# A change to a kernel

A Trainium2 kernel in raw Bass. Each change is traced through the code before it is run; then its result is given, and at the end why.

## The inputs

From the reference program:

~~~python
D_MODEL = 1024
BATCH = 1
SEQ = 512
DEPTH = 2
N_MIXERS = 2
EPS = 1e-6
SSM_EXPAND = 2
SSM_D_INNER = SSM_EXPAND * D_MODEL
SSM_HEAD_DIM = 64
SSM_HEADS = SSM_D_INNER // SSM_HEAD_DIM
SSM_GROUPS = 8
SSM_HEADS_PER_GROUP = SSM_HEADS // SSM_GROUPS
SSM_STATE = 128
SSM_CONV = 4
SSM_CHUNK = 128
SSM_BC_DIM = SSM_GROUPS * SSM_STATE
SSM_CONV_DIM = SSM_D_INNER + 2 * SSM_BC_DIM
SSM_IN_DIM = SSM_D_INNER + SSM_CONV_DIM + SSM_HEADS
ATT_HEAD_DIM = 64
ATT_Q_HEADS = D_MODEL // ATT_HEAD_DIM
ATT_KV_HEADS = 4
ATT_GQA = ATT_Q_HEADS // ATT_KV_HEADS
ATT_WIDTH = ATT_Q_HEADS * ATT_HEAD_DIM
ATT_KV_WIDTH = ATT_KV_HEADS * ATT_HEAD_DIM
ATT_IN_DIM = 2 * ATT_WIDTH + 2 * ATT_KV_WIDTH
WINDOW = 128
ATT_BLOCK = 128
ROPE_THETA = 500000.0
ROPE_DIM = ATT_HEAD_DIM // 4
N_SSM_LAYERS = (DEPTH + 1) // 2
N_ATT_LAYERS = DEPTH // 2
CHUNK = 64
D_CONV = D_MODEL // 2
N_CONV_GROUPS = 4
CONV_WIDTH = 31
D_POOL = D_MODEL // 2
POOL_WINDOWS = (2, 4, 8, 16)
HG_HEADS = 8
HG_DV = HG_DK
def setup_inputs(seed=0):
    out = dict(first_inputs(seed))
    for name, value in second_inputs(seed + 1).items():
        if name != "x":
            out[name + "_2"] = value
    return out
def setup_inputs(seed=0):
    import zlib
    import numpy as np
    out = dict(_drawn_inputs(seed))
    spreads = {}
    factors = {'att_sinks': 6.453,
     'cp_dw_b_2': 8.0,
     'cp_ln_g_2': 3.464,
     'cp_ln_b_2': 8.0,
     'cp_pool_scale_2': 2.769,
     'hg_gn_g_2': 3.843}
    for name, (base, spread) in spreads.items():
        noise = np.random.default_rng([zlib.crc32(name.encode()), seed]).standard_normal(out[name].shape)
        drawn = base * np.exp(spread * noise) if base else spread * noise
        out[name] = __import__('jax').numpy.asarray(drawn.astype(out[name].dtype))
    for name, factor in factors.items():
        out[name] = (out[name] * factor).astype(out[name].dtype)
    return out
~~~

## The kernel

This version passes the check below. Parts that the changes do not touch are left out, as marked.

~~~python
from contextlib import ExitStack
import concourse.bass as bass
import numpy as np
from concourse import mybir
ALU = mybir.AluOpType
ACT = mybir.ActivationFunctionType
AX = mybir.AxisListType
F32 = mybir.dt.float32
F32R = mybir.dt.float32r
I32 = mybir.dt.int32
U32 = mybir.dt.uint32
P = 128
L = 512
D = 1024
KT = D // P
NCH = L // P
EPS = 1e-6
SI = 2048
# ... lines 19 to 21 left out
HD = 64
SB0, SC0, SDT0 = 2 * SI, 2 * SI + 1024, 2 * SI + 2048
TAPS = 4
KVH = 4
CW = 31
# ... lines 27 to 32 left out
HP = P // 2
DFF = 2816
FT = DFF // P
UC = 256
LEAD = {"ssm": 2, "att": 2, "cp": 2, "up0": 1, "hg": 1, "up1": 1}
HALVES = 4
# ... lines 39 to 47 left out
P_CONVW, P_DW = 0, 128
P_PRE, P_POST, P_CONVB, P_GATE, P_MIX, P_FFN, P_FINAL, P_GN = 256, 272, 288, 320, 336, 352, 368, 376
P_DWB, P_LNG, P_LNB, P_PSC, P_LB, P_SKIP = 384, 388, 392, 396, 400, 416
# ... lines 51 to 84 left out
        self.tiles, self.first, self.last = tiles, first, last
        self.cols = max(c + n for c, _, n in pieces)
def plan(w):
    units, phases = [], {}
    state = {"tile": 0}
    def add(name, weight, columns, shares):
        u0, t0 = len(units), state["tile"]
# ... lines 92 to 96 left out
        lo, hi, a, b = phases.get(name, (u0, None, t0, None))
        phases[name] = (lo, len(units), a, state["tile"])
# ... lines 99 to 133 left out
def build(nc, x, positions, pre_norm, post_norm, ssm_w_in, ssm_conv_w, ssm_conv_b, ssm_dt_bias,
# ... lines 135 to 138 left out
    units, phases = plan({
        "ssm_in": ssm_w_in[0], "ssm_out": ssm_w_out[0], "att_in": att_w_in[0], "att_out": att_w_out[0],
        "cp_in": cp_w_in[0], "cp_out": cp_w_out[0], "hg_in": hg_w_in[0], "hg_out": hg_w_out[0],
        "w1": [ffn_w1[0], ffn_w1[1]], "w3": [ffn_w3[0], ffn_w3[1]], "w2": [ffn_w2[0], ffn_w2[1]]})
# ... lines 143 to 148 left out
    def tiles_of(name):
        return range(phases[name][2], phases[name][3])
# ... lines 151 to 153 left out
        first = range(u0, u0 + LEAD.get(name, 0))
# ... lines 155 to 161 left out
    def end_of(name):
        return unit_end[phases[name][1] - 1]
    split0, n = {}, 0
    for name, count in (("pre0", KT), ("y", 16), ("pre1", KT), ("att", KT), ("pre2", KT), ("cp", KT),
# ... lines 166 to 173 stand in the diff
        def sem(name):
            return ctx.enter_context(nc.semaphore(name))
        cst = sb("cst", [P, C_N])
        ones = sb("ones", [P, P])
        prm = sb("prm", [P, 4 * P])
        eps_col = sb("eps_col", [P, 1])
        xT = sb("xT", [P, KT, L])
        hh_at = nc.sbuf_base() if callable(nc.sbuf_base) else nc.sbuf_base
        hh = sb("hh", [P, KT, L], F32R)
        hl = sb("hl", [P, KT, L], F32R)
# ... lines 184 to 186 left out
        sq = sb("sq", [P, 2, L])
        val = sb("val", [P, 2, L])
        root = sb("root", [P, L])
        rstd = sb("rstd", [P, L])
        sqsum = sb("sqsum", [P, L])
# ... lines 192 to 197 left out
            def take(self, name, shape, dt=F32):
                size = 4
                for d in shape[1:]:
                    size *= d
                t = nc.alloc_sbuf_tensor_at(name, shape, dt, offset=a0 + self.at)
                self.at += -(-size // 32) * 32
                assert self.at <= arena_bytes, (name, self.at)
                return t
        ident = cst[:, C_ID:C_ID + P]
        R = Region()
# ... lines 208 to 210 left out
        R = Region()
# ... lines 212 to 227 left out
        R = Region(after_y - 12 * 2048)
        dtmp = [R.take(f"m_dt{i}", [SH, L]) for i in range(10)]
        acs = R.take("m_acs", [SH, L])
        hcol = R.take("m_hcol", [SH, 4])
# ... lines 232 to 238 stand in the diff
        yo_a = nc.alloc_sbuf_tensor_at("a_yo", [P, KT, L], F32, offset=a0 + R.at)
# ... lines 240 to 244 left out
        kd = R.take("a_kd", [P, 2, 2, L])
# ... lines 246 to 253 left out
        R = Region(2048)
        trig = [R.take(f"a_trig{i}", [P, L]) for i in range(3)]
        R = Region()
# ... lines 257 to 264 left out
        ub = R.take("c_u", [P, 4, 16 + L])
# ... lines 266 to 271 left out
        R = Region()
        gh = R.take("f_h", [P, FT, L], F32R)
        gl = R.take("f_l", [P, FT, L], F32R)
        rows_out = nc.alloc_sbuf_tensor_at("rows_out", [P, NCH, D], F32, offset=hh_at)
        R = Region()
        hoh = R.take("h_oh", [P, KT, L], F32R)
# ... lines 278 to 282 left out
        hg = R.take("h_g", [P, 3, L])
        XL = R.take("h_x", [P, 3, L])
        SM = R.take("h_sm", [P, 2, L])
# ... lines 286 to 292 left out
        gp = [ctx.enter_context(nc.psum_tensor(f"gp{i}", [P, L], F32)) for i in range(4)]
        mp = [ctx.enter_context(nc.psum_tensor(f"mp{i}", [P, L], F32)) for i in range(4)]
# ... lines 295 to 299 left out
        gemm_part = sem("gemm_part")
        bank_read = [sem(f"bank_read{i}") for i in range(4)]
        value_ready, hi_ready, split_done = sem("value_ready"), sem("hi_ready"), sem("split_done")
        sq_ready, sq_added, sum_ready, rstd_ready = (sem(s) for s in ("sq_ready", "sq_added", "sum_ready", "rstd_ready"))
# ... lines 304 to 317 left out
        bc_ready, e_ready, seg_ready, dec_ready, gc_ready = (sem(s) for s in (
# ... lines 319 to 325 stand in the diff
        s_ready, s_read, m_ready, p_ready, pn_ready, pt_turned, pt_copied, pv_done = (sem(s) for s in (
# ... lines 327 to 347 left out
        def tile_whole(eng, t):
            eng.wait_ge(gemm_part, part_end[t])
        def tile_taken(eng, t):
            eng.wait_ge(bank_read[t % 4], t // 4 + 1)
        def out_tile(name, k):
            return phases[name][2] + k
        in_names = ["ssm", "att", "cp", "up0", "hg", "up1"]
        out_names = ["ssm_out", "att_out", "cp_out", "down0", "hg_out", "down1"]
# ... lines 356 to 362 left out
        norm_cols = (P_PRE, P_PRE + KT, P_MIX, P_FFN, P_MIX + KT, P_FFN + KT, P_FINAL)
# ... lines 364 to 396 left out
        def _(sp):
# ... lines 398 to 402 left out
            for q, (u, i) in enumerate(halves):
# ... lines 404 to 415 left out
                dst = stage[:, s, 0:(kb - ka) * un.cols].rearrange("p (k n) -> p k n", k=kb - ka)
                for c, n0, w in un.pieces:
                    src = un.w[(un.k0 + ka) * P:(un.k0 + kb) * P, n0:n0 + w].rearrange("(k p) n -> p k n", p=P)
                    sp.dma_start(dst[:, :, c:c + w], src).then_inc(landed[s], 16)
            for c in range(NCH):
                sp.wait_ge(odd_ready if c % 2 else even_ready, c // 2 + 1)
# ... lines 422 to 431 stand in the diff
            return dp[:, g, :] if g < 2 else sig[:, g - 2, :]
        @block.gpsimd
        def _(pool):
            count = [0] * HALVES
            for q, (u, i) in enumerate(halves):
                un, s = units[u], q % HALVES
# ... lines 438 to 448 left out
                if q < EARLY:
                    pool.wait_ge(hi_done, q + 1)
                    pool.tensor_tensor(wl[:, s, part], stage[:, s, part], wh[:, s, part].bitcast(F32),
                                       ALU.subtract).then_inc(early_split, 1)
                    continue
                pool.tensor_scalar(wl[:, s, part], stage[:, s, part], -1.0, 1.0, ALU.mult,
# ... lines 455 to 466 stand in the diff
                q = place[u, half]
# ... lines 468 to 472 left out
            def weights_at(u, k):
                un, half = units[u], int(k >= units[u].kt // 2)
# ... lines 475 to 486 stand in the diff
                            weights_whole(u, k // (KT // 2))
                        for m, t in enumerate(units[u].tiles):
                            if k == 0 and t >= 4:
                                pe.wait_ge(bank_read[t % 4], t // 4)
                            cols = slice(m * P, (m + 1) * P)
                            bank = gp[t % 4]
                            pe.matmul(bank[:, :], wvh[:, cols], hi(k), start=(k == 0), stop=False)
                            pe.matmul(bank[:, :], wvl[:, cols], hi(k), start=False, stop=False)
                            mm = pe.matmul(bank[:, :], wvh[:, cols], lo(k), start=False, stop=(k == KT - 1))
                            if k == KT // 2 - 1 and t == units[u].tiles[-1]:
# ... lines 497 to 503 stand in the diff
                for u in range(u0 + lead, u1):
                    un = units[u]
                    for m, t in enumerate(un.tiles):
                        bank = gp[t % 4]
                        if m == 0:
# ... lines 509 to 514 stand in the diff
                                if m == 0:
                                    weights_whole(u, 1)
                            kk = un.k0 + k
                            if t == t0:
                                pe.wait_ge(split_done, split(kk) + 1)
                            cols = slice(m * P, (m + 1) * P)
                            start = un.first and k == 0
                            stop = un.last and k == un.kt - 1
                            wvh, wvl = weights_at(u, k)
                            pe.matmul(bank[:, :], wvh[:, cols], hi(kk), start=start, stop=False)
                            pe.matmul(bank[:, :], wvl[:, cols], hi(kk), start=False, stop=False)
                            mm = pe.matmul(bank[:, :], wvh[:, cols], lo(kk), start=False, stop=stop)
                            if k == un.kt // 2 - 1 and m == len(un.tiles) - 1:
# ... lines 528 to 536 stand in the diff
                        pass
                else:
# ... lines 539 to 546 stand in the diff
                if k % 2 == 0:
# ... lines 548 to 564 left out
            def mamba():
# ... lines 566 to 616 left out
                def y_tile(g, t):
# ... lines 618 to 621 left out
                    for c in range(NCH):
                        s = slice(c * P, (c + 1) * P)
                        for j in range(2):
                            h = 2 * t + j
                            mm = pe.matmul(mp[t][j * HD:(j + 1) * HD, s], xdt[:, c, h * HD:(h + 1) * HD], G[:, h, s],
                                           start=True, stop=(c == 0))
                        for j in range(2 if c else 0):
                            h = 2 * t + j
                            mm = pe.matmul(mp[t][j * HD:(j + 1) * HD, s], Hs[:, c - 1, h * HD:(h + 1) * HD],
# ... lines 631 to 637 stand in the diff
                            if slot == 5:
# ... lines 639 to 654 left out
                    for slot in range(6):
                        if g < SG and (g or slot > 1):
                            run(gran, 2)
                        mix(slot)
                        if g == SG:
                            run(gran_out, (2, 4, 4, 4, 4, 4)[slot])
# ... lines 661 to 670 stand in the diff
                        if j < 2 and h:
# ... lines 672 to 674 left out
                        src = qraw[:, j, :] if j < 2 else kvraw[:, :]
# ... lines 676 to 706 left out
                def pv(h, i):
# ... lines 708 to 714 stand in the diff
                                           vt[:, h % 2, n - 1 + half, :], pT[:, i % 2, j, half, :],
# ... lines 716 to 722 stand in the diff
                            run(gran, (2, 1, 1, 1, 1, 1, 1, 1, 0, 1, 0)[k])
# ... lines 724 to 735 left out
                        rotate(h, (2,))
# ... lines 737 to 743 stand in the diff
                    if t >= 2:
                        pe.wait_ge(conv_ready, t - 1)
                    for m in range(8):
                        for b in range(SHIFTS):
                            mm = pe.matmul(mp[t % 2][b * CB:(b + 1) * CB, :], taps[:, m, t, b, :],
                                           shifted[t % 3][:, b, m * SHIFTS:m * SHIFTS + L],
                                           start=(m == 0), stop=(m == 7))
                    mm.then_inc(conv_whole, 1)
                run(gran, 16)
                convolve(0)
                run(gran, 4)
                convolve(1)
                run(gran)
                convolve(2)
                pe.wait_ge(poolw_landed, 16)
# ... lines 759 to 765 stand in the diff
                pe.wait_ge(conv_ready, 3)
                for t in range(4):
                    if t == 3:
                        pe.wait_ge(conv_ready, 4)
                    mm = pe.matmul(mp[0][:, :], ones[:, :], acc[:, t, :], start=(t == 0), stop=(t == 3))
                mm.then_inc(mean_ready, 1)
                gran = granules("cp_out", lambda k: ch[:, k, :], lambda k: cl[:, k, :],
                                lambda k: split0["cp"] + (k + 4) % KT)
                run(gran, 3)
                for t in range(4):
                    pe.wait_ge(lsq_ready, t + 1)
                    pe.matmul(mp[1][:, :], ones[:, :], sq[:, t % 2, :], start=(t == 0),
                              stop=(t == 3)).then_inc(var_ready, 1)
                run(gran)
# ... lines 780 to 789 left out
            def hgrn():
# ... lines 791 to 800 left out
                        tile_taken(pe, tiles_of("hg")[0] + 8 * (n // 2) + j)
# ... lines 802 to 838 left out
                    tile_taken(pe, tiles_of("hg")[0] + 8 * p + 4 + j)
# ... lines 840 to 883 left out
# ... lines 884 to 890 stand in the diff
                    mm = pe.transpose(mp[k % 2][:, c * P:(c + 1) * P], val[:, k % 2, c * P:(c + 1) * P], ident)
# ... lines 892 to 894 left out
            conv_pool()
            ffn(0, 3)
            hgrn()
            ffn(1, 5, turn_out)
            pe.wait_ge(sq_added, (KT - 1) * (pre_round[6] + 1))
            for c in range(NCH):
                mm = pe.matmul(mp[3][:, c:c + 1], sqsum[:, c * P:(c + 1) * P], ones[:, 0:1], start=True, stop=True)
            mm.then_inc(sum_ready, 1)
        @block.scalar
        def _(act):
            steps = [0]
            def step(ins):
                ins.then_inc(act_step, 1)
                steps[0] += 1
# ... lines 909 to 920 stand in the diff
                else:
# ... lines 922 to 950 stand in the diff
                for k in range(KT):
# ... lines 952 to 962 stand in the diff
# ... lines 963 to 966 left out
            def mamba():
# ... lines 968 to 971 left out
                act.activation(u[:, :], u[:, :], ACT.Identity, bias=hcol[:, 0:1]).then_inc(dt_read, 1)
# ... lines 973 to 1014 left out
                def decay_between(g, h):
                    act.wait_ge(seg_ready, 4 * g + h + 1)
                    act.activation(G[:, h, :], G[:, h, :], ACT.Exp, scale=-1.0).then_inc(dec_ready, 1)
                def gate_square(g, t):
                    n = 2 * g + t
                    act.wait_ge(yg_ready, n + 1)
                    act.activation(sq[:, t, :], val[:, t, :], ACT.Square).then_inc(gsq_ready, 1)
# ... lines 1022 to 1028 stand in the diff
                    p = g - 1
                    for slot in range(6):
# ... lines 1031 to 1053 left out
                        if g < SG:
# ... lines 1055 to 1058 left out
                            if slot == 4:
# ... lines 1060 to 1069 stand in the diff
                def gate(h, j):
                    tile_taken(act, tiles_of("att")[0] + 5 * h + 3 + j)
# ... lines 1072 to 1082 left out
                def copy_p(h, i):
# ... lines 1084 to 1087 left out
                    act.activation(pT[:, i % 2, :, k0:, :],
                                   mp[2][:, :].rearrange("p (j k i) -> p j k i", j=2, k=2)[:, :, k0:, :],
                                   ACT.Copy).then_inc(pt_copied, 1)
# ... lines 1091 to 1093 left out
                for h in range(KVH + 1):
                    for k in range(12):
                        if h:
                            if 0 <= k - 2 < 8:
# ... lines 1098 to 1109 stand in the diff
                def shift(t):
# ... lines 1111 to 1117 left out
                def add_bias(t):
                    act.wait_ge(conv_whole, t + 1)
                    act.activation(acc[:, t, :], mp[t % 2][:, :], ACT.Identity,
                                   bias=prm[:, P_DWB + t:P_DWB + t + 1]).then_inc(conv_ready, 1)
# ... lines 1122 to 1129 left out
                add_bias(0)
# ... lines 1131 to 1137 stand in the diff
                                   scale=prm[:, P_PSC + g:P_PSC + g + 1]).then_inc(value_ready, 1)
                    act.wait_ge(value_ready, n0 + g + 1)
                    act.activation(ch[:, 4 + g, :], ub[:, g, 16:], ACT.Copy).then_inc(hi_ready, 1)
                add_bias(3)
                for t in range(4):
# ... lines 1143 to 1145 left out
                    act.activation(sq[:, t % 2, :], acc[:, t, :], ACT.Square).then_inc(lsq_ready, 1)
                load_ln()
                act.wait_ge(var_ready, 4)
                inverse_root(mp[1], 4 * P, lrstd[:, :]).then_inc(lrstd_ready, 1)
                for t in range(4):
                    act.wait_ge(ln_ready, t + 1)
                    act.activation(acc[:, t, :], acc[:, t, :], ACT.Silu,
                                   bias=prm[:, P_LNB + t:P_LNB + t + 1]).then_inc(value_ready, 1)
# ... lines 1154 to 1166 stand in the diff
                act.activation(lbc[:, 0:2, :], lbc[:, 0:2, :], ACT.Exp).then_inc(lb_exp, 1)
                t0 = tiles_of("hg")[0]
                def take(p, j):
                    if j in (2, 3):
                        v, f, done = hb[:, p % 2, j - 2, :], ACT.Sigmoid, fsig_ready
                    elif j >= 6:
                        v, f, done = hg[:, (2 * p + j - 6) % 3, :], ACT.Silu, hgate_ready
                    else:
                        return
                    tile_taken(act, t0 + 8 * p + j)
                    act.activation(v, v, f).then_inc(done, 1)
# ... lines 1178 to 1202 left out
                def copy_vt(p, j):
# ... lines 1204 to 1206 left out
                    act.activation(hvt[:, p % 2, j, :], mp[2][:, :], ACT.Copy).then_inc(vt_ready, 1)
                def head_square(n):
# ... lines 1209 to 1211 left out
                    act.activation(sq[:, n % 2, :], mp[3][:, :], ACT.Square).then_inc(hsq_ready, 1)
                def head_root(n):
                    act.wait_ge(hsum_ready, n + 1)
                    if n:
# ... lines 1216 to 1222 stand in the diff
                        if p:
# ... lines 1224 to 1247 left out
            def last_norm():
# ... lines 1249 to 1255 stand in the diff
                load_ln()
                act.wait_ge(sum_ready, r + 1)
                step(act.activation(root[:, 0:NCH], mp[3][:, 0:NCH], ACT.Ln, bias=eps_col[:, 0:1], scale=1.0 / D))
                after()
                act.activation(rstd[:, 0:NCH], root[:, 0:NCH], ACT.Exp, scale=-0.5).then_inc(rstd_ready, 1)
                act.wait_ge(rstd_ready, r + 1)
                for c in (1, 3):
                    act.activation(rows_out[:, c, :], rows_out[:, c, :], ACT.Copy,
                                   scale=rstd[:, c:c + 1]).then_inc(odd_ready, 1)
# ... lines 1265 to 1277 left out
        def _(dve):
            steps = [0]
            def step(ins):
                ins.then_inc(dve_step, 1)
                steps[0] += 1
                return steps[0]
            def after(n=None):
                dve.wait_ge(dve_step, steps[0] if n is None else n)
            def value_slot(n):
                if n >= 2:
                    dve.wait_ge(split_done, n - 1)
                return val[:, n % 2, :]
            def low(n, hi, lo):
                dve.wait_ge(hi_ready, n + 1)
                dve.tensor_tensor(lo, val[:, n % 2, :], hi.bitcast(F32), ALU.subtract).then_inc(split_done, 1)
            def value_of_x(v, k):
                x_wait(dve, v, k)
                col = norm_cols[v] + k
                dve.tensor_scalar(value_slot(split0[f"pre{v}"] + k), xT[:, k, :], prm[:, col:col + 1], None,
                                  ALU.mult).then_inc(value_ready, 1)
# ... lines 1298 to 1312 stand in the diff
                    if k < KT:
# ... lines 1314 to 1321 stand in the diff
                dve.wait_ge(x_turned, k + 1)
                dve.tensor_copy(xT[:, k, :], mp[1 + k % 2][:, :]).then_inc(x_tile, 1)
# ... lines 1324 to 1326 left out
            dve.tensor_copy(prm[:, 2 * P:3 * P], mp[0][:, 2 * P:3 * P]).then_inc(prm_ready, 1)
# ... lines 1328 to 1335 left out
            def mamba():
# ... lines 1337 to 1341 left out
                def take(g, j):
                    t, n = ssm0 + 6 * g + j, 4 * g + j
                    tile_whole(dve, t)
                    if j >= 4:
                        if g:
                            dve.wait_ge(yg_ready, 2 * g - 5 + j)
                        dst = sz[:, j - 4, :]
                    else:
                        if n >= 2:
                            dve.wait_ge(conv_done, n - 1)
                        dst = raw[:, n % 2, TAPS - 1:]
                    dve.tensor_tensor(dst, gp[t % 4][:, :], rstd[:, :], ALU.mult).then_inc(bank_read[t % 4], 1)
# ... lines 1354 to 1472 left out
                for g in range(SG + 1):
                    p = g - 1
                    for slot in range(6):
# ... lines 1476 to 1506 left out
                        if g == SG:
                            for k in y_split[slot]:
# ... lines 1509 to 1529 stand in the diff
                    after()
                    step(dve.tensor_scalar(posf[:, :], posf[:, :], cst[:, C_INV:C_INV + 1], None, ALU.mult))
                    after()
                    for dst, shift in ((sinT, 0.0), (cosT, 0.25)):
                        step(dve.tensor_scalar(t0[:, :], posf[:, :], 0.15915494309189535, shift, ALU.mult, ALU.add))
# ... lines 1535 to 1585 left out
                def take(h, j):
                    t = tiles_of("att")[0] + 5 * h + j
                    tile_whole(dve, t)
                    if h:
                        dve.wait_ge(qk_ready, h)
                    dst = qraw[:, j, :] if j < 2 else kvraw[:, :] if j == 2 else sgate[:, h % 2, j - 3, :]
                    dve.tensor_tensor(dst, gp[t % 4][:, :], rstd[:, :], ALU.mult).then_inc(bank_read[t % 4], 1)
                def rope(h, tiles):
                    t0 = tiles_of("att")[0] + 5 * h
# ... lines 1595 to 1617 left out
                for h in range(KVH + 1):
                    for k in range(12):
# ... lines 1620 to 1637 left out
                        if h < KVH and k == 10:
                            if h == 0:
                                dve.wait_ge(sin_done, 1)
                            rope(h, (0, 1))
                for k in range(KT):
# ... lines 1643 to 1651 stand in the diff
                x_wait(dve, 6, k)
                if k >= 2:
                    dve.wait_ge(out_turned, k - 1)
                else:
                    dve.wait_ge(split_done, n - 1)
                dve.tensor_scalar(val[:, k % 2, :], xT[:, k, :], prm[:, P_FINAL + k:P_FINAL + k + 1], None,
                                  ALU.mult).then_inc(value_ready, 1)
            def add_to_x(name, v):
                for k in range(KT + 1):
                    if k < KT:
                        t = out_tile(name, k)
                        tile_whole(dve, t)
                        dve.tensor_tensor(xT[:, k, :], gp[t % 4][:, :], xT[:, k, :], ALU.add).then_inc(bank_read[t % 4], 1)
                        if v == 6:
                            out_value(k)
                        else:
                            value_of_x(v, k)
                    if k > 0:
                        if v == 6:
# ... lines 1671 to 1678 stand in the diff
                for b in (2, 3):
# ... lines 1680 to 1685 stand in the diff
                                           eye[:, :].unsqueeze(1).unsqueeze(1).to_broadcast([P, 8, SHIFTS, CB]),
# ... lines 1687 to 1693 stand in the diff
                        dst = ub[:, i - 8, 16:]
                    elif i % 4 < 2:
                        dst = sig[:, j, :]
                    else:
                        dst = apad[:, 2 * half + j, CW - 1:CW - 1 + L]
                    tile_whole(dve, t0 + i)
                    dve.tensor_tensor(dst, gp[(t0 + i) % 4][:, :], rstd[:, :], ALU.mult).then_inc(bank_read[(t0 + i) % 4], 1)
# ... lines 1701 to 1770 left out
            def hgrn():
                t0 = tiles_of("hg")[0]
# ... lines 1773 to 1788 left out
                def take(p, j):
                    t, b = t0 + 8 * p + j, p % 2
                    tile_whole(dve, t)
                    if j < 6:
                        if p >= 2:
                            dve.wait_ge(ho_ready, 2 * (p - 1))
                        dst = (hq, hb, hvt)[j // 2][:, b, j % 2, :]
                    else:
                        dst = hg[:, (2 * p + j - 6) % 3, :]
                    dve.tensor_tensor(dst, gp[t % 4][:, :], rstd[:, :], ALU.mult).then_inc(bank_read[t % 4], 1)
# ... lines 1799 to 1916 left out
# ... lines 1917 to 1924 stand in the diff
            ffn(0, 3)
            dve.wait_ge(rstd_ready, pre_round[4] + 1)
            hgrn()
            dve.wait_ge(rstd_ready, pre_round[5] + 1)
            ffn(1, 5)
            dve.wait_ge(rstd_ready, pre_round[6] + 1)
# ... lines 1931 to 1954 left out
~~~

## The check

Each version is built for the chip and then run in the instruction-level simulator with its race detector on. The run must end, and the outputs must be finite and agree with the reference within bounds. A version can fail by a data race, a semaphore race, a deadlock, NaN or inf, wrong values, a read of memory that it has not written, or a refusal by the build. The simulator fills memory that was never written with NaN and refuses most reads of bytes that still belong to an earlier tile.

## Change 1, to the kernel above

~~~diff
--- before.py
+++ after.py
@@ -166,8 +166,14 @@
                         ("pre3", KT), ("up0", FT), ("pre4", KT), ("hg", KT), ("pre5", KT), ("up1", FT), ("out", 0)):
         split0[name] = n
         n += count
+    unvalued = [split0[f"pre{v}"] for v in range(3)]
+    value0 = {name: n - KT * sum(u < n for u in unvalued) for name, n in split0.items()}
     y_split = [range(0, 4), range(4, 8), range(8, 10), range(10, 12), range(12, 13), range(13, 14)]
     pre_round, post_round = [0, 2, 4, 5, 6, 7, 8], [1, 3]
+    direct = (1, 2, 3, 4)
+    own_eps = post_round[0]
+    def adds_before(r):
+        return sum(KT - 1 - (i in direct) + (i == own_eps) for i in range(r))
     with ExitStack() as ctx:
         def sb(name, shape, dt=F32):
             return ctx.enter_context(nc.sbuf_tensor(name, shape, dt))
@@ -232,7 +238,7 @@
         yl = nc.alloc_sbuf_tensor_at("m_yl", [P, 16, L], F32R, offset=a0)
         R = Region(after_y)
         yo_m = R.take("m_yo", [P, KT, L])
-        rg = R.take("m_rg", [P, L])
+        geps = R.take("m_geps", [P, L])
         R = Region()
         oh = R.take("a_oh", [P, KT, L], F32R)
         ol = R.take("a_ol", [P, KT, L], F32R)
@@ -319,7 +325,7 @@
             "bc_ready", "e_ready", "seg_ready", "dec_ready", "gc_ready"))
         st_ready, h_ready, y_ready, y_read, yg_ready, gsq_ready = (sem(s) for s in (
             "st_ready", "h_ready", "y_ready", "y_read", "yg_ready", "gsq_ready"))
-        gate_sq, gate_sum, gate_rstd = (sem(s) for s in ("gate_sq", "gate_sum", "gate_rstd"))
+        gate_sq, gate_sum, gate_eps = (sem(s) for s in ("gate_sq", "gate_sum", "gate_eps"))
         posi_landed, trig_ready, sin_done = sem("posi_landed"), sem("trig_ready"), sem("sin_done")
         rot_read = sem("rot_read")
         rot_ready, v_turned, qk_ready = sem("rot_ready"), sem("v_turned"), sem("qk_ready")
@@ -422,10 +428,10 @@
                 sp.dma_start(out[0, c * P:(c + 1) * P, :], rows_out[:, c, :]).then_inc(out_landed, 16)
             sp.wait_ge(out_landed, 16 * NCH)
         def add_square(eng, r, k):
-            if k:
+            if 0 < k < KT - (r in direct):
                 eng.wait_ge(sq_ready, KT * r + k + 1)
-                n = (KT - 1) * r + k - 1
-                if k > 1:
+                n = adds_before(r) + (r == own_eps) + k - 1
+                if n > adds_before(r):
                     eng.wait_ge(sq_added, n)
                 eng.tensor_tensor(sqsum[:, :], sqsum[:, :], sq[:, k % 2, :], ALU.add).then_inc(sq_added, 1)
         def window_out(g):
@@ -455,12 +461,6 @@
                                    ALU.mult).then_inc(neg_done, 1)
                 pool.wait_ge(neg_done, q + 1 - EARLY)
                 pool.dma_start(wl[:, s, part], stage[:, s, part], accum_op=ALU.add).then_inc(lo_landed[s], 16)
-                if i == 0:
-                    continue
-                for v, name in ((1, "att"), (2, "cp")):
-                    if u == phases[name][0] + 1:
-                        for k in range(1, KT):
-                            add_square(pool, pre_round[v], k)
         @block.tensor
         def _(pe):
             def weights_whole(u, half):
@@ -475,12 +475,14 @@
                 ka, kb = rows_of(u, half)
                 s, at = place[u, half] % HALVES, (k - ka) * un.cols
                 return wh[:, s, at:at + un.cols], wl[:, s, at:at + un.cols]
-            def granules(name, hi, lo, split, lead=0, after_first=None, ahead=None):
+            def granules(name, hi, lo, split, lead=0, after_first=None, ahead=None, sum_early=False, squares=None):
                 u0, u1, t0, _ = phases[name]
                 for k in range(KT if lead else 0):
                     if ahead:
                         ahead(k)
                     pe.wait_ge(split_done, split(k) + 1)
+                    if sum_early and k == KT - 1:
+                        after_first()
                     for u in range(u0, u0 + lead):
                         wvh, wvl = weights_at(u, k)
                         if k in (0, KT // 2):
@@ -497,7 +499,7 @@
                                 mm.then_inc(first_used, 1)
                             if k == KT - 1:
                                 mm.then_inc(gemm_part, 1)
-                            if k == KT - lead and t == t0 and after_first:
+                            if k == KT - lead and t == t0 and after_first and not sum_early:
                                 after_first()
                             if k >= KT - 2:
                                 yield
@@ -509,6 +511,8 @@
                             weights_whole(u, 0)
                         if un.first and t >= 4:
                             pe.wait_ge(bank_read[t % 4], t // 4)
+                        if un.first and squares is not None and t - t0 >= 4:
+                            pe.wait_ge(sq_ready, KT * squares + t - t0 - 3)
                         for k in range(un.kt):
                             if k == un.kt // 2:
                                 yield
@@ -528,9 +532,9 @@
                                 mm.then_inc(first_used, 1)
                         mm.then_inc(gemm_part, 1)
                         yield
-            def h_granules(name, norm, lead=0, after_first=None, ahead=None):
+            def h_granules(name, norm, lead=0, after_first=None, ahead=None, sum_early=False):
                 return granules(name, lambda k: hh[:, k, :], lambda k: hl[:, k, :], lambda k: split0[norm] + k,
-                                lead, after_first, ahead)
+                                lead, after_first, ahead, sum_early)
             def run(gran, n=None):
                 if n is None:
                     for _ in gran:
@@ -539,8 +543,12 @@
                     for _ in range(n):
                         next(gran, None)
             def sum_squares(r):
-                pe.wait_ge(sq_added, (KT - 1) * (r + 1))
-                pe.matmul(mp[3][:, :], ones[:, :], sqsum[:, :], start=True, stop=True).then_inc(sum_ready, 1)
+                pe.wait_ge(sq_added, adds_before(r + 1))
+                mm = pe.matmul(mp[3][:, :], ones[:, :], sqsum[:, :], start=True, stop=r not in direct)
+                if r in direct:
+                    pe.wait_ge(sq_ready, KT * (r + 1))
+                    mm = pe.matmul(mp[3][:, :], ones[:, :], sq[:, (KT - 1) % 2, :], start=False, stop=True)
+                mm.then_inc(sum_ready, 1)
             def turn_x(k):
                 if k >= KT:
                     return
@@ -631,7 +639,7 @@
                                            EC[:, h, s], start=False, stop=True)
                     mm.then_inc(y_ready, 1)
                 gran_out = granules("ssm_out", lambda k: (hh if k < KT else hl)[:, k % KT, :],
-                                    lambda k: yl[:, k, :], lambda k: split0["y"] + k)
+                                    lambda k: yl[:, k, :], lambda k: split0["y"] + k, squares=post_round[0])
                 for g in range(SG + 1):
                     def mix(slot):
                         if g == 0:
@@ -661,10 +669,10 @@
                 pe.wait_ge(gate_sq, 1)
                 pe.matmul(mp[3][:, :], ones[:, :], sqsum[:, :], start=True, stop=True).then_inc(gate_sum, 1)
                 run(gran_out)
-                pe.wait_ge(gate_rstd, 1)
+                pe.wait_ge(gate_eps, 1)
                 sum_squares(post_round[0])
             def attention():
-                gran = h_granules("att", "pre1", LEAD["att"], lambda: sum_squares(pre_round[1]))
+                gran = h_granules("att", "pre1", LEAD["att"], lambda: sum_squares(pre_round[1]), sum_early=True)
                 def rotate(h, tiles):
                     for j in tiles:
                         tile_taken(pe, tiles_of("att")[0] + 5 * h + j)
@@ -708,7 +716,7 @@
                     t, n = i // 4, i % 4
                     pe.wait_ge(pt_copied, 8 * h + i + 1)
                     if i in (0, 4) and 2 * h + i // 4:
-                        pe.wait_ge(value_ready, split0["att"] + 2 * h + i // 4)
+                        pe.wait_ge(value_ready, value0["att"] + 2 * h + i // 4)
                     for j in range(2):
                         for half in range(0 if n else 1, 2):
                             mm = pe.matmul(mp[3][j * HD:(j + 1) * HD, n * P:(n + 1) * P],
@@ -716,7 +724,7 @@
                                            start=(half == 0 or n == 0), stop=(half == 1))
                     mm.then_inc(pv_done, 1)
                 gran_out = granules("att_out", lambda k: oh[:, k, :], lambda k: ol[:, k, :],
-                                    lambda k: split0["att"] + k)
+                                    lambda k: split0["att"] + k, squares=post_round[1])
                 for h in range(KVH + 1):
                     for k in range(11):
                         if h < KVH:
@@ -737,7 +745,7 @@
                 run(gran_out)
                 sum_squares(post_round[1])
             def conv_pool():
-                gran = h_granules("cp", "pre2", LEAD["cp"], lambda: sum_squares(pre_round[2]))
+                gran = h_granules("cp", "pre2", LEAD["cp"], lambda: sum_squares(pre_round[2]), sum_early=True)
                 def convolve(t):
                     pe.wait_ge(taps_ready, t + 1)
                     pe.wait_ge(shifts_landed[t], 16 * SHIFTS * SHIFTS)
@@ -759,7 +767,7 @@
                 for g in range(4):
                     pe.wait_ge(window_ready, g + 1)
                     if g >= 2:
-                        pe.wait_ge(value_ready, split0["cp"] + g - 1)
+                        pe.wait_ge(value_ready, value0["cp"] + g - 1)
                     pe.matmul(mp[2 + g % 2][:, :], poolw[:, g, :], window_out(g), start=True,
                               stop=True).then_inc(pool_ready, 1)
                 convolve(3)
@@ -884,7 +892,7 @@
                 head_sum(HH - 1)
                 run(gran_out)
             def turn_out(k):
-                pe.wait_ge(value_ready, split0["out"] + k + 1)
+                pe.wait_ge(value_ready, value0["out"] + k + 1)
                 if k >= 2:
                     pe.wait_ge(out_copied, k - 1)
                 for c in range(NCH):
@@ -909,12 +917,12 @@
                 return steps[0]
             def after(n=None):
                 act.wait_ge(act_step, steps[0] if n is None else n)
-            def high(n, dst):
-                act.wait_ge(value_ready, n + 1)
-                act.activation(dst, val[:, n % 2, :], ACT.Copy).then_inc(hi_ready, 1)
+            def high(name, k, dst):
+                act.wait_ge(value_ready, value0[name] + k + 1)
+                act.activation(dst, val[:, (split0[name] + k) % 2, :], ACT.Copy).then_inc(hi_ready, 1)
             def square(r, k, src):
                 if k:
-                    n = (KT - 1) * r + k - 2
+                    n = adds_before(r) + (r == own_eps) + k - 2
                     if n > 0:
                         act.wait_ge(sq_added, n)
                     dst = sq[:, k % 2, :]
@@ -922,29 +930,29 @@
                     if r:
                         act.wait_ge(sum_ready, r)
                     dst = sqsum[:, :]
-                act.activation(dst, src[:, k, :], ACT.Square).then_inc(sq_ready, 1)
+                act.activation(dst, src, ACT.Square).then_inc(sq_ready, 1)
             def load_ln():
                 act.preload_act_table_set("natural_log")
-            def inverse_root(bank, n, dst):
-                step(act.activation(root[:, :], bank[:, :], ACT.Ln, bias=eps_col[:, 0:1], scale=1.0 / n))
+            def inverse_root(bank, n, dst, eps=True):
+                if eps:
+                    step(act.activation(root[:, :], bank[:, :], ACT.Ln, bias=eps_col[:, 0:1], scale=1.0 / n))
+                else:
+                    step(act.activation(root[:, :], bank[:, :], ACT.Ln, scale=1.0 / n))
                 after()
                 return act.activation(dst, root[:, :], ACT.Exp, scale=-0.5)
             def take_rstd(r):
                 load_ln()
                 act.wait_ge(sum_ready, r + 1)
-                inverse_root(mp[3], D, rstd[:, :]).then_inc(rstd_ready, 1)
-            def post_norm_of(i, yo):
+                inverse_root(mp[3], D, rstd[:, :], r != own_eps).then_inc(rstd_ready, 1)
+            def post_norm_of(i):
                 for k in range(KT):
-                    tile_taken(act, out_tile(out_names[i], k))
-                    square(post_round[i], k, yo)
+                    t = out_tile(out_names[i], k)
+                    tile_whole(act, t)
+                    square(post_round[i], k, gp[t % 4][:, :])
                 take_rstd(post_round[i])
-            def value_of_x(v, k):
-                n = split0[f"pre{v}"] + k
+            def high_of_x(v, k):
                 w = prm[:, norm_cols[v] + k:norm_cols[v] + k + 1]
                 x_wait(act, v, k)
-                if n >= 2:
-                    act.wait_ge(split_done, n - 1)
-                act.activation(val[:, n % 2, :], xT[:, k, :], ACT.Copy, scale=w).then_inc(value_ready, 1)
                 act.activation(hh[:, k, :], xT[:, k, :], ACT.Copy, scale=w).then_inc(hi_ready, 1)
             def pre_norm_of(v):
                 r = pre_round[v]
@@ -952,11 +960,11 @@
                     if k == 0 and v:
                         h_free(act, v)
                     if v <= 2:
-                        value_of_x(v, k)
+                        high_of_x(v, k)
                     else:
-                        high(split0[f"pre{v}"] + k, hh[:, k, :])
+                        high(f"pre{v}", k, hh[:, k, :])
                     x_wait(act, v, k)
-                    square(r, k, xT)
+                    square(r, k, xT[:, k, :])
                 take_rstd(r)
             act.dma_start(ident, shape_const[:, C_ID:C_ID + P]).then_inc(const_landed, 16)
             load_norms(act)
@@ -1022,7 +1030,7 @@
                 def high_y(k):
                     if k == 0:
                         act.wait_ge(gemm_part, end_of("ssm"))
-                    act.wait_ge(value_ready, split0["y"] + k + 1)
+                    act.wait_ge(value_ready, value0["y"] + k + 1)
                     act.activation((hh if k < KT else hl)[:, k % KT, :], y[:, k, :], ACT.Copy).then_inc(hi_ready, 1)
                 act.wait_ge(prm_ready, 2)
                 for g in range(SG + 1):
@@ -1060,10 +1068,7 @@
                                 silu(g, 2)
                 for k in range(14, 16):
                     high_y(k)
-                load_ln()
-                act.wait_ge(gate_sum, 1)
-                inverse_root(mp[3], SI, rg[:, :]).then_inc(gate_rstd, 1)
-                post_norm_of(0, yo_m)
+                post_norm_of(0)
             def attention():
                 act.dma_start(posi[:, :], positions[0:1, :].to_broadcast([P, L])).then_inc(posi_landed, 16)
                 act.dma_start(sinks[:, :], att_sinks[0:1, :].to_broadcast([P, 16])).then_inc(posi_landed, 16)
@@ -1098,12 +1103,12 @@
                                 copy_p(h - 1, k - 2)
                             if k in (7, 11):
                                 n = 2 * (h - 1) + (k == 11)
-                                high(split0["att"] + n, oh[:, n, :])
+                                high("att", n, oh[:, n, :])
                             if k < 8:
                                 exps(h - 1, k)
                         if h < KVH and k in (7, 9):
                             gate(h, (k - 7) // 2)
-                post_norm_of(1, yo_a)
+                post_norm_of(1)
             def conv_pool():
                 act.dma_start(poolw[:, :, :], cp_pool_w[0].rearrange("g c d -> c g d")).then_inc(poolw_landed, 16)
                 t0 = tiles_of("cp")[0]
@@ -1131,7 +1136,7 @@
                 shift(3)
                 add_bias(1)
                 add_bias(2)
-                n0 = split0["cp"]
+                n0 = value0["cp"]
                 for g in range(4):
                     act.wait_ge(pool_ready, g + 1)
                     act.activation(ub[:, g, 16:], mp[2 + g % 2][:, :], ACT.Copy,
@@ -1154,13 +1159,13 @@
                     act.wait_ge(value_ready, n0 + 4 + t + 1)
                     act.activation(ch[:, t, :], acc[:, t, :], ACT.Copy).then_inc(hi_ready, 1)
             def ffn(i, v):
-                t0, n0 = tiles_of(f"up{i}")[0], split0[f"up{i}"]
+                t0 = tiles_of(f"up{i}")[0]
                 for n in range(FT // 2):
                     for j in range(2):
                         tile_taken(act, t0 + 4 * n + j)
                         act.activation(sq[:, j, :], sq[:, j, :], ACT.Silu).then_inc(silu_ready, 1)
                     for j in range(2):
-                        high(n0 + 2 * n + j, gh[:, 2 * n + j, :])
+                        high(f"up{i}", 2 * n + j, gh[:, 2 * n + j, :])
             def hgrn():
                 act.dma_start(lmask[:, :], level_mask).then_inc(mask_landed, 16)
                 act.wait_ge(lb_diff, 1)
@@ -1216,7 +1221,7 @@
                         act.wait_ge(hscaled, n)
                     inverse_root(mp[2], P, root[:, :]).then_inc(hrstd_ready, 1)
                 def head_high(n):
-                    high(split0["hg"] + n, hoh[:, n, :])
+                    high("hg", n, hoh[:, n, :])
                 for p in range(HH // 2 + 1):
                     for k in range(16):
                         n, s = 2 * (p - 1) + k // 8, k % 8
@@ -1249,7 +1254,7 @@
                 r = pre_round[6]
                 for k in range(KT):
                     x_wait(act, 6, k)
-                    square(r, k, xT)
+                    square(r, k, xT[:, k, :])
                     act.wait_ge(out_turned, k + 1)
                     act.activation(rows_out[:, :, k * P:(k + 1) * P],
                                    mp[k % 2][:, :].rearrange("p (c d) -> p c d", c=NCH), ACT.Copy).then_inc(out_copied, 1)
@@ -1298,15 +1303,21 @@
             def low_of_x(v, k):
                 if k == 0 and v:
                     h_free(dve, v)
-                low(split0[f"pre{v}"] + k, hh[:, k, :], hl[:, k, :])
+                n, col = split0[f"pre{v}"] + k, norm_cols[v] + k
+                if v <= 2:
+                    dve.wait_ge(hi_ready, n + 1)
+                    dve.scalar_tensor_tensor(hl[:, k, :], xT[:, k, :], prm[:, col:col + 1], hh[:, k, :].bitcast(F32),
+                                             ALU.mult, ALU.subtract).then_inc(split_done, 1)
+                else:
+                    low(n, hh[:, k, :], hl[:, k, :])
                 if v not in (1, 2):
                     add_square(dve, pre_round[v], k)
             def post_norm_of(i, yo):
                 v = i + 1
                 dve.wait_ge(rstd_ready, post_round[i] + 1)
                 n = [0] * KT
-                for k in range(KT + 2):
-                    if 0 < k <= KT:
+                for k in range(KT + 1):
+                    if k:
                         after(n[k - 1])
                         dve.tensor_tensor(xT[:, k - 1, :], xT[:, k - 1, :], yo[:, k - 1, :],
                                           ALU.add).then_inc(x_tile, 1)
@@ -1314,8 +1325,10 @@
                         col = P_POST + KT * i + k
                         n[k] = step(dve.scalar_tensor_tensor(yo[:, k, :], yo[:, k, :], prm[:, col:col + 1],
                                                              rstd[:, :], ALU.mult, ALU.mult))
-                    if k > 1:
-                        low_of_x(v, k - 2)
+                    if k > 2:
+                        add_square(dve, pre_round[v], k - 2)
+                    if k:
+                        low_of_x(v, k - 1)
             dve.memset(ones[:, :], 1.0)
             dve.memset(eps_col[:, :], EPS).then_inc(const_set, 1)
             def take_x(k):
@@ -1509,21 +1522,26 @@
                                 low_y(k)
                 for k in range(14, 16):
                     low_y(k)
-                dve.wait_ge(gate_rstd, 1)
+                dve.wait_ge(gate_sum, 1)
+                dve.tensor_scalar(geps[:, :], mp[3][:, :], EPS * (D / P) / SI, EPS * EPS * (D / P), ALU.mult,
+                                  ALU.add).then_inc(gate_eps, 1)
                 for k in range(KT):
                     t = out_tile("ssm_out", k)
                     tile_whole(dve, t)
-                    dve.tensor_tensor(yo_m[:, k, :], gp[t % 4][:, :], rg[:, :], ALU.mult).then_inc(bank_read[t % 4], 1)
-                    if k:
-                        add_square(dve, post_round[0], k - 1)
-                add_square(dve, post_round[0], KT - 1)
+                    dve.tensor_copy(yo_m[:, k, :], gp[t % 4][:, :]).then_inc(bank_read[t % 4], 1)
+                    if k == 0:
+                        dve.wait_ge(gate_eps, 1)
+                        dve.wait_ge(sq_ready, KT * own_eps + 1)
+                        dve.tensor_tensor(sqsum[:, :], sqsum[:, :], geps[:, :], ALU.add).then_inc(sq_added, 1)
+                    add_square(dve, post_round[0], k)
                 post_norm_of(0, yo_m)
+            def attention_setup():
+                for b in range(2):
+                    step(dve.memset(kd[HD:, b, 0, :], 0.0))
+                    step(dve.memset(kd[0:HD, b, 1, :], 0.0))
             def attention():
                 parts = two_pi_parts()
                 posf, t0, t1 = trig[0], trig[1], trig[2]
-                for b in range(2):
-                    step(dve.memset(kd[HD:, b, 0, :], 0.0))
-                    step(dve.memset(kd[0:HD, b, 1, :], 0.0))
                 def tables():
                     dve.wait_ge(posi_landed, 32)
                     step(dve.tensor_copy(posf[:, :], posi[:, :]))
@@ -1643,9 +1661,7 @@
                     t = out_tile("att_out", k)
                     tile_whole(dve, t)
                     dve.tensor_copy(yo_a[:, k, :], gp[t % 4][:, :]).then_inc(bank_read[t % 4], 1)
-                    if k:
-                        add_square(dve, post_round[1], k - 1)
-                add_square(dve, post_round[1], KT - 1)
+                    add_square(dve, post_round[1], k)
                 post_norm_of(1, yo_a)
             def out_value(k):
                 n = split0["out"] + k
@@ -1671,8 +1687,7 @@
                             add_square(dve, pre_round[v], k - 1)
                         else:
                             low_of_x(v, k - 1)
-            def conv_pool():
-                t0 = tiles_of("cp")[0]
+            def conv_setup():
                 step(dve.memset(apad[:, :, 0:CW - 1], 0.0))
                 step(dve.memset(apad[:, :, CW - 1 + L:], 0.0))
                 step(dve.tensor_tensor(eye[:, :], ident[:, 0:CB], ident[:, CB:2 * CB], ALU.add))
@@ -1680,6 +1695,9 @@
                     after()
                     step(dve.tensor_tensor(eye[:, :], eye[:, :], ident[:, b * CB:(b + 1) * CB], ALU.add))
                 after()
+                step(dve.memset(ub[:, :, 0:16], 0.0))
+            def conv_pool():
+                t0 = tiles_of("cp")[0]
                 def tap_matrix(t):
                     cols = prm[:, P_DW:P_DW + P].rearrange("p (m r) -> p m r", m=8)[:, :, SHIFTS * t:SHIFTS * (t + 1)]
                     step(dve.tensor_tensor(taps[:, :, t, :, :],
@@ -1687,7 +1705,6 @@
                                            cols.unsqueeze(3).to_broadcast([P, 8, SHIFTS, CB]), ALU.mult))
                     after()
                     dve.memset(taps[P - CB:, 7, t, :, :], 0.0).then_inc(taps_ready, 1)
-                step(dve.memset(ub[:, :, 0:16], 0.0))
                 def take(i):
                     half, j = i // 4, i % 2
                     if i >= 8:
@@ -1917,8 +1934,10 @@
                 low(split0["hg"] + HH - 1, hoh[:, HH - 1, :], hol[:, HH - 1, :])
                 add_to_x("hg_out", 5)
             mamba()
+            attention_setup()
             dve.wait_ge(rstd_ready, pre_round[1] + 1)
             attention()
+            conv_setup()
             dve.wait_ge(rstd_ready, pre_round[2] + 1)
             conv_pool()
             dve.wait_ge(rstd_ready, pre_round[3] + 1)
~~~

### Trace

1. Hunks in order.
 - Tables: `value0`, `direct`, `own_eps` and `adds_before` are new.
 - SBUF: `rg` becomes `geps`, same shape. Semaphore `gate_rstd` becomes `gate_eps`.
 - `add_square`: new bounds and counts on `sq_added`. Pool's `add_square` loop is removed.
 - PE `granules`: `sum_early` and `squares` are new. `sum_squares` may add a second matmul into `mp[3]`.
 - PE mamba, attention and conv: pass the new arguments, wait on `gate_eps`, and count `value_ready` by `value0`.
 - ACT: `high` takes a name; `square` takes an AP; `inverse_root` can omit eps; post norm squares read `gp` banks; `high_of_x` writes no `val`.
 - DVE: `low_of_x` computes from `xT`; the post norm is reordered; `geps` is made; plain copies go to `yo_m`; two setup functions are moved earlier.

2. `value0`. Offsets: pre0 0, y 8, pre1 24, att 32, pre2 40, cp 48. Only pre0, pre1 and pre2 lose their `value_ready` increments. y gives 8-8=0, att 32-16=16 after 16 y values, cp 48-24=24 after 8 more, and out subtracts 24. The `val` slot still comes from `split0`, whose parity is unchanged because 8 is even. The renamed waits agree.

3. `high_of_x` and `low_of_x`. Does DVE read `xT` and `hh` after their writes? ACT runs `x_wait(act, v, k)`, writes `hh` and increments `hi_ready`; DVE waits `hi_ready` at n+1 before `scalar_tensor_tensor`. That wait also implies the xT add. Its operands are SBUF tensors and a [P,1] scalar, which VectorE takes. The product is the old value, so hi and lo still sum to it. Closed.

4. `post_norm_of` on DVE, k=0..8. At k=0 it scales tile 0. At k=3 it adds xT tile 2, scales tile 3, adds square 1 and lowers tile 2. At k=8 it adds square 6 and lowers tile 7. Squares 1 to 6 are added once each. Square 7 goes to PE: `pe.wait_ge(sq_ready, KT * (r + 1))`, then a matmul on `sq[:, 1, :]`. ACT's `take_rstd` waits `sum_ready` r+1 at the end of the same round, so slot 1 is not overwritten while PE reads it. Closed.

5. Counts of `sq_added`. `adds_before` gives 0, 7, 14, 20, 26, 32, 39, 46, 53, 60 for r=0..9. Round 1 has the eps add plus squares 1 to 6, seven in all. In round 1, `add_square` k=1 waits 8, which is the eps add; ACT `square` k=3 waits 9, which is square 1. Rounds 2, 3 and 4 have six adds each. Rounds 0 and 5 to 8 have seven each. The total over all rounds is 60.

6. Every waiter on `sq_added` against that total. `square`, `add_square` and `sum_squares` use `adds_before`. One more waiter stands at the end of the tensor block: `pe.wait_ge(sq_added, (KT - 1) * (pre_round[6] + 1))`. With KT=8 and `pre_round[6]`=8 it asks for 63. No hunk covers it: the `turn_out` hunk ends before `conv_pool()`, and the next hunk is in the scalar block. In the old kernel nine rounds of seven made exactly 63. Now 60 is the last value.

7. Could an unseen increment supply the other three? The new per-round waits use exact values from `adds_before`, and the old ones used exactly 7 per round. A hidden increment would already have let the old waits pass early. The gate sum uses `gate_sq`, a different semaphore. The three missing adds are explained: four direct rounds remove four and eps adds one. PE therefore stops before the four last matmuls; `sum_ready` never reaches 9; ACT's `last_norm` waits `sum_ready` r+1=9; `rstd_ready` and `odd_ready` never come, and SP cannot finish its output DMAs.

8. Gate algebra. Raw output is scaled by 1/sqrt(S/SI+EPS), so the right root is over mean(raw²)+EPS*(S/SI+EPS). `geps` is EPS*(D/P)*(S/SI+EPS); the ones matmul sums 128 equal rows and the scale is 1/D, giving EPS*(S/SI+EPS). `inverse_root` then takes no bias. Correct. PE waits `gate_eps` before it overwrites `mp[3]`.

9. Does ACT's round-1 write of `sqsum` race PE's gate matmul, now that ACT no longer waits `gate_sum`? ACT waits `tile_whole` of output tile 0, which needs y split 15. Before the gate matmul PE runs 22 granules of `gran_out`. Whether tile 0 completes within them depends on `plan`, whose lines are left out. The `y_split` pacing (14 and 15 after the slots) suggests it does not, but this stays undecided.

10. `gp` banks. ACT's square and DVE's `tensor_copy` both wait for the whole tile, then both read `gp[t % 4]`. The Trainium skill's PSUM page says ScalarE and VectorE reading one bank and quadrant at once collide on hardware, reads included. No data order is violated, since neither writes. Whether the race detector counts two reads is not shown. Reuse by PE is covered: `bank_read` for DVE, and for tile 4 `sq_ready` at 8r+1 for ACT.

11. `sum_early`. At k=7 PE has split 8 of pre1 and then waits `sq_added` 20 and `sq_ready` 24. DVE adds square 6 before lowering tile 7, and ACT's square 7 needs nothing from PE. No cycle.

12. Moved setups. `attention_setup` comes after `post_norm_of(0, yo_m)`, whose last `low_of_x` wait on `hi_ready` implies the last read of `yo_m`. All ssm_out tiles were whole, so PE has finished its operands. ACT no longer reads `yo_m` or `yo_a`. `conv_setup` follows the same pattern. Removing Pool's adds leaves its DMA waits alone.

13. Weighing. The stranded wait for 63 with 60 increments is met on every schedule. The two-reader bank access in step 10 and the order in step 9 are possible race reports that would come earlier in time, but neither is established. The forecast is a hang at the tensor engine's last wait on `sq_added`.

Verdict before the run: it deadlocks (chance of passing: 3 in 100).

### Result

The version failed with a data race.

~~~text
PsumBankConflict: PSUM bank conflict (core 0): Activation READ(gp1) and the earlier DVE READ(gp1) both use PSUM bank 1, partitions 0-31, and nothing orders them: the earlier instruction is DVE instruction #451 and engine Activation is only synchronized with DVE instructions through #449.
Prior Instruction I-15479 : DVE TensorCopy wait:S[gemm_part]>=62 out=[dt.float32@m_yo_80_set:[[4096, 128], [1, 512]]] in=[dt.float32@gp1_set:[[512, 128], [1, 512]]]  update:S[bank_read1]++1
Current Instruction I-13247 : ACT Activation wait:S[sum_ready]>=1 out=[dt.float32@sqsum_set:[[512, 128], [1, 512]]] in=[dt.float32@gp1_set:[[512, 128], [1, 512]], 0, 1, 0] func=ActivationFunctionType.Square  update:S[sq_ready]++1
~~~

## Trying a fix

Step 10 found this: DVE instruction #451 copies `gp1` to `yo_m` while the Activation Square into `sqsum` reads bank 1. DVE must wait for each square before copying, in both post norms. Step 6's missed wait needs mending too; step 9's `sqsum` order, left undecided, gets a wait as well.

~~~diff
--- before.py
+++ after.py
@@ -905,5 +905,5 @@
             hgrn()
             ffn(1, 5, turn_out)
-            pe.wait_ge(sq_added, (KT - 1) * (pre_round[6] + 1))
+            pe.wait_ge(sq_added, adds_before(pre_round[6] + 1))
             for c in range(NCH):
                 mm = pe.matmul(mp[3][:, c:c + 1], sqsum[:, c * P:(c + 1) * P], ones[:, 0:1], start=True, stop=True)
@@ -1069,4 +1069,5 @@
                 for k in range(14, 16):
                     high_y(k)
+                act.wait_ge(gate_sum, 1)
                 post_norm_of(0)
             def attention():
@@ -1529,4 +1530,5 @@
                     t = out_tile("ssm_out", k)
                     tile_whole(dve, t)
+                    dve.wait_ge(sq_ready, KT * post_round[0] + k + 1)
                     dve.tensor_copy(yo_m[:, k, :], gp[t % 4][:, :]).then_inc(bank_read[t % 4], 1)
                     if k == 0:
@@ -1661,4 +1663,5 @@
                     t = out_tile("att_out", k)
                     tile_whole(dve, t)
+                    dve.wait_ge(sq_ready, KT * post_round[1] + k + 1)
                     dve.tensor_copy(yo_a[:, k, :], gp[t % 4][:, :]).then_inc(bank_read[t % 4], 1)
                     add_square(dve, post_round[1], k)
~~~

Each copy now follows the ACT read of its bank, and `bank_read` then covers both reads. ACT's square k needs only adds up to square k-2, so no cycle forms. The `gate_sum` wait is one that DVE already makes before tile 0, and it orders the write of `sqsum`. The last wait asks for 60, the true total. The remaining risk is a second fault in left-out lines or in the moved setups; it is modest. Chance of passing: 84 in 100.

The patched version passed the check.

The run confirms the four waits together on the simulator, not on a chip, and tests none alone. The patch cures the conflict, giving up the overlap of the two reads; ACT's `gate_sum` wait may be more order than needed, as step 9 left open. "DVE must wait" is too strong: ACT waiting on `bank_read` would also order the reads. "needs only adds" omits `tile_whole`, `sum_ready` and `gate_sum`.

## Why change 1 failed

The rule that decides the case is in the message, and the Trainium skill's PSUM page states it too: two engines may not use one PSUM bank in the same 32-partition quadrant unless something orders them, reads included. Before the change ACT squared `yo` in SBUF after `tile_taken`, so it never read the output bank.

The final wait follows a second rule: a wait may not ask for more increments than the program makes.

A chip would be harmed when the reads overlap: the PSUM page measured ScalarE-read with VectorE-read on one bank and quadrant as `PSUM_COLLISION` on 20 of 20 executes, with mostly wrong data. No chip run of this kernel is shown.

The trace in hindsight. Step 10 met the failing pair, quoted the collision rule with "reads included", and then set it aside: "No data order is violated" and "Whether the race detector counts two reads is not shown". The result reports two reads as a conflict, so the rule needed no write. Step 13 then called it only "possible", although both engines wait for the same PE tile and no printed line orders one read after the other. The conflict also comes at round 1, long before the final tensor wait.

Steps 5 to 7 recount correctly: 60 increments against a wait for 63. By that count the hang is a second fault, but no run showed it, since the conflict stopped the simulator first. The patched version removes it with `adds_before(pre_round[6] + 1)`.

Step 9 stayed open. The patched version restores ACT's wait on `gate_sum`, which orders the write of `sqsum`.

To carry over. When a change lets a second engine read a PSUM bank that another engine already evacuates in the same quadrant, look for an order between the two reads, by a direct wait or through other waits, because a shared wait on the producer does not order them. Rank such a conflict by its place in time against any later stranded wait.
